# A change to a kernel

A Trainium2 kernel in raw Bass for eight cores. Each change is traced through the code before it is run; then its result is given, and at the end why.

## The inputs

From the reference program:

~~~python
D_MODEL = 4096
BATCH = 4
SEQ = 4096
DEPTH = 1
MIX_WIDTH = D_MODEL
HEAD_DIM = 128
A_WIDTH = MIX_WIDTH // 2
A_HEADS = A_WIDTH // HEAD_DIM
A_KEY_DIM = 128
A_KEY_WIDTH = A_HEADS * A_KEY_DIM
B_WIDTH = MIX_WIDTH - A_WIDTH
B_GROUP_DIM = 128
B_GROUPS = B_WIDTH // B_GROUP_DIM
GMLP_CHUNK = 128
GLA_CHUNK = 64
IN_COLS = 2 * A_KEY_WIDTH + 2 * A_WIDTH + 2 * B_WIDTH
D_FF = ((8 * D_MODEL + 3 * 256 - 1) // (3 * 256)) * 256
PLE_DIM = 256
EPS = 1e-6
kernel_name = "hymba_hgrn2_gmlp_hybrid"
def setup_inputs(seed: int = 0) -> dict:
    key = jax.random.key(seed)
    ks = jax.random.split(key, 20)
    nrm = jax.random.normal
    f32 = jnp.float32
    def gain(k, shape):
        return 1.0 + 0.01 * nrm(k, shape, f32)
    return {
        "x": nrm(ks[0], (BATCH, SEQ, D_MODEL), f32),
        "p": nrm(ks[1], (DEPTH, BATCH, SEQ, PLE_DIM), f32),
        "pre_mix_w": gain(ks[2], (DEPTH, D_MODEL)),
        "w_in": nrm(ks[3], (DEPTH, D_MODEL, IN_COLS), f32) * D_MODEL ** -0.5,
        "lb_param": nrm(ks[4], (DEPTH + 1, A_KEY_WIDTH), f32) * 0.5,
        "a_norm_w": gain(ks[5], (DEPTH, A_WIDTH)),
        "gmlp_ln_w": gain(ks[6], (DEPTH, B_WIDTH)),
        "gmlp_ln_b": 0.01 * nrm(ks[7], (DEPTH, B_WIDTH), f32),
        "w_spatial": nrm(ks[8], (DEPTH, B_GROUPS, GMLP_CHUNK, GMLP_CHUNK), f32) * GMLP_CHUNK ** -0.5,
        "b_spatial": gain(ks[9], (DEPTH, B_GROUPS, GMLP_CHUNK)),
        "w_out": nrm(ks[10], (DEPTH, MIX_WIDTH, D_MODEL), f32) * MIX_WIDTH ** -0.5,
        "post_mix_w": gain(ks[11], (DEPTH, D_MODEL)),
        "pre_ffn_w": gain(ks[12], (DEPTH, D_MODEL)),
        "w_gate": nrm(ks[13], (DEPTH, D_MODEL, D_FF), f32) * D_MODEL ** -0.5,
        "w_up": nrm(ks[14], (DEPTH, D_MODEL, D_FF), f32) * D_MODEL ** -0.5,
        "w_down": nrm(ks[15], (DEPTH, D_FF, D_MODEL), f32) * D_FF ** -0.5,
        "post_ffn_w": gain(ks[16], (DEPTH, D_MODEL)),
        "w_ple": nrm(ks[17], (DEPTH, PLE_DIM, D_MODEL), f32) * PLE_DIM ** -0.5,
        "w_ple_gate": nrm(ks[18], (DEPTH, D_MODEL, D_MODEL), f32) * D_MODEL ** -0.5,
        "post_ple_w": gain(ks[19], (DEPTH, D_MODEL)),
    }
~~~

## The kernel

This version passes the check below. Parts that the changes do not touch are left out, as marked.

~~~python
import numpy as np
import concourse.bass as bass
import concourse.mybir as mybir
from contextlib import ExitStack
from concourse.bass_utils import run_bass_kernel_spmd
F32, BF16 = mybir.dt.float32, mybir.dt.bfloat16
AF = mybir.ActivationFunctionType
ALU = mybir.AluOpType
AX = mybir.AxisListType
D = 4096
KC = 32
T = 1024
# ... lines 13 to 15 left out
NP = NJ // 2
NG = 2 * (NP - 2)
ND = KC // 2
NT = NG + 2 * ND
# ... lines 20 to 23 left out
SIGNALS = {
    "pe": {"setup": "cols resones wt rst bias", "rstd": "hones mones xones fones tones", "proj": "proj", "front": "vT kT",
           "score": "score", "update": "us", "out_a": "o oones", "value": "v", "gmlp": "u z", "mix_out": "out",
           "ramp": "ramp pramp", "mixer": "ga up", "product": "P", "down": "dn", "gate": "pg pl"},
# ... lines 28 to 37 left out
class Count:
    def __init__(self, nc, es, engine):
        self.of, self.n, self.at, self.dry = {}, {}, {}, True
        for name, things in SIGNALS[engine].items():
            sem = es.enter_context(nc.semaphore(f"{engine}_{name}"))
# ... lines 43 to 47 left out
    def inc(self, thing, *key):
        name, sem = self.of[thing]
        self.n[name] = self.n.get(name, 0) + 1
        self.at[(thing,) + key] = self.n[name]
        return sem, 1
    def when(self, thing, *key):
        return self.sem(thing), 0 if self.dry else self.at[(thing,) + key]
class Landings:
    def __init__(self, nc, es, name, n):
        self.sems = [es.enter_context(nc.semaphore(f"{name}_landed{i}")) for i in range(n)]
        self.i, self.at, self.dry = 0, {}, True
    def restart(self):
        self.i, self.dry = 0, False
    def inc(self, *key):
        n = len(self.sems)
        self.at[key] = (self.sems[self.i % n], 16 * (self.i // n + 1))
        self.i += 1
        return self.at[key][0], 16
    def when(self, *key):
        return (self.sems[0], 0) if self.dry else self.at[key]
class Dry:
    def then_inc(self, sem, n):
        return self
# ... lines 71 to 78 left out
    def wait_ge(self, sem, value):
        if self.seen.get(sem.name, 0) < value:
            self.e.wait_ge(sem, value)
            self.seen[sem.name] = value
class Ticks:
# ... lines 84 to 87 left out
    def tick(self, n=1):
        while n and self.todo:
            flow, i = self.todo[0]
            if i == flow.steps:
                self.todo.pop(0)
                continue
# ... lines 94 to 99 left out
def build(NB=2, NPB=2, chunks=CHUNKS):
# ... lines 101 to 110 left out
    w_up = din("w_up", [NJ, 128, 4096])
    w_down = din("w_down", [KC, 128, NJ * 128])
    w_pg = din("w_pg", [KC, 128, 34 * 128])
    vecs_a = din("vecs_a", [112, 128])
    vecs_b = din("vecs_b", [128, 128])
    lnb_row = din("lnb_row", [1, 2048])
    b_sp = din("b_spatial", [1, 2048])
    w_sp = din("w_spatial", [16, 128, 128])
    y = nc.dram_tensor("y", [NB, 2, KC, 128, 512], F32, kind="ExternalOutput").ap()
    def scratch(name, shape, dt=F32):
        return nc.dram_tensor(name, shape, dt).ap()
    mixd = scratch("mixd", [2, KC, 128, 512])
    x1d = scratch("x1d", [2, KC, 128, 512])
    actd = scratch("actd", [NP, 128, 2048], BF16)
    accd = scratch("accd", [2, KC, 128, 512])
    ffd = scratch("ffd", [2, KC, 128, 512])
    td = scratch("td", [2, KC, 128, 512])
    x2d = scratch("x2d", [2, KC, 128, 512])
    rsd = scratch("rsd", [1, 2048])
    wmtd = scratch("wmtd", [128, 2048], BF16)
    biasd = scratch("biasd", [128, 2048])
    sd = scratch("sd", [128, 2048])
    with ExitStack() as es:
        def sb(name, shape, dt):
            return es.enter_context(nc.sbuf_tensor(name, shape, dt))
        ra_sb = sb("ra", [128, 64 * 512], BF16)
        rb_sb = sb("rb", [128, 64 * 512], BF16)
        wk_sb = sb("wk", [128, 77 * 512], BF16)
        cols = sb("cols", [128, 240], F32)
        lbc = sb("lbc", [128, 16], F32)
        oml = sb("oml", [128, 16], F32)
        ident = sb("ident", [128, 128], BF16)
        onesf = sb("onesf", [128, 128], F32)
        mask64 = sb("mask64", [64, 64], F32)
        st = sb("st", [128, 112], F32)
        psum = [es.enter_context(nc.psum_tensor(f"ps{i}", [128, 512], F32)) for i in range(8)]
        pe, dve, act, pool = (Count(nc, es, n) for n in ("pe", "dve", "act", "pool"))
        wl, ld, sto = (Landings(nc, es, n, k) for n, k in (("w", 8), ("load", 40), ("store", 40)))
        block = es.enter_context(nc.Block())
        W0 = 128
        def uv(u, n, dt=BF16):
            big, o = (ra_sb, 0) if u < 64 else (rb_sb, 64) if u < W0 else (wk_sb, W0)
            ap = big[:, (u - o) * 512:(u - o + n) * 512]
            return ap.bitcast(F32) if dt is F32 else ap
        def W(i):
            return W0 + i
        def R(i):
            return 64 * i
        def F(u):
            return uv(u, 2, F32)
        def slab(r, kc, half):
            return uv(R(r) + kc * 2 + half, 1)
        def pbf(i):
            return psum[i][:].bitcast(BF16)
        Sv = uv(W(69), 8, F32).rearrange("p (h v) -> p h v", v=128)
        identf = uv(W(62), 1, F32)[:, 0:128]
        MA, MB, XA, XB = (F(W(u)) for u in (61, 63, 65, 67))
        MACC, XACC = (MA, MB), (XA, XB)
        AC = [F(W(u)) for u in (44, 46, 73, 75)]
        EV = [F(W(u)) for u in (48, 50, 52, 54, 56, 58, 69, 71, 73, 75)]
        EP = [F(W(u)) for u in (45, 47, 49, 51, 53, 55, 57, 59, 73, 75)]
        anw = cols[:, 96:112]
        def wmix(k):
            return cols[:, k:k + 1]
        def wffn(k):
            return cols[:, 32 + k:33 + k]
        def wpmix(k):
            return cols[:, 112 + k:113 + k]
        def wpffn(k):
            return cols[:, 144 + k:145 + k]
        def wpple(k):
            return cols[:, 176 + k:177 + k]
        def stage(g):
            return 0 if g < NG else 1 + (g - NG) // ND
        def pair(g):
            return (g - NG) % ND
        def plain(g):
            return g >= NG and pair(g) == 0
# ... lines 189 to 191 left out
        def plan(stage, key, ap, u0, nu, nk, ncols):
            wat[stage + key] = len(wseq)
# ... lines 194 to 204 left out
        for bk in range(NB):
# ... lines 206 to 230 left out
            for g in range(NG):
# ... lines 232 to 234 left out
            for g in range(NG, NT):
                j0, nj = chunks[stage(g) - 1]
# ... lines 237 to 253 left out
        def operands(s, bk):
            rh, rc = (NPB + bk) % 2, 1 - (NPB + bk) % 2
            if s == 0:
                return quarters(rc), [sixteen(rh, i) for i in (1, 2, 3, 0)]
            if s == 1:
                return ([sixteen(*a) for a in ((rh, 3), (rh, 1), (rh, 2), (rc, 2))],
                        [sixteen(*a) for a in ((rc, 3), (rc, 0), (rh, 0), (rc, 1))])
            return ([sixteen(*a) for a in ((rh, 1), (rc, 0), (rh, 0), (rh, 2))],
                    [sixteen(*a) for a in ((rc, 3), (rc, 2), (rh, 3), (rc, 1))])
        def weight_sums(g, bk):
            if (g if stage(g) == 0 else g + 1) % 2 == 0:
                return [uv(W(16 + 4 * i), 4).rearrange("p (a n) -> p a n", n=512) for i in range(3)]
            return [operands(stage(g), bk)[0][1][:, 4 * i:4 * i + 4, :] for i in range(3)]
# ... lines 267 to 272 left out
        def wview(i):
            _, u0, nu, nk, ncols = wseq[i]
# ... lines 275 to 312 left out
        for bk in range(NB):
# ... lines 314 to 316 left out
        class Norm1:
# ... lines 318 to 325 left out
            def load(self, q, i):
                half, ps, kc = self.seq[i]
                j = i - len(self.bufs)
                if j >= 0:
                    _, pj, kj = self.seq[j]
                    if pj:
                        q.wait_ge(*dve.when("h", self.s, j))
                    elif kj:
# ... lines 334 to 337 left out
            def sync(self, q, i):
                nb = len(self.bufs)
                if i == 0:
                    self.gates[0](q)
                    for j in range(nb - 1):
                        self.load(q, j)
                i = self.at[i][0]
                if i is not None and i + nb - 1 < len(self.seq):
                    self.load(q, i + nb - 1)
            def scalar(self, q, i):
# ... lines 348 to 359 left out
                elif kc == 0:
# ... lines 361 to 375 left out
            def vector(self, q, i):
# ... lines 377 to 386 left out
                elif ps:
# ... lines 388 to 393 left out
        class Setup:
# ... lines 395 to 399 left out
            def sync(self, q, i):
# ... lines 401 to 406 left out
                elif i == 6:
# ... lines 408 to 414 left out
                elif i == 11:
# ... lines 416 to 424 left out
            def tensor(self, q, i):
# ... lines 426 to 433 left out
                elif i == 5:
# ... lines 435 to 437 left out
                elif 7 <= i <= 10:
# ... lines 439 to 447 left out
            def vector(self, q, i):
# ... lines 449 to 452 left out
                elif 1 <= i <= 4:
                    q.wait_ge(*pe.when("wt", i - 1))
                    q.e.tensor_copy(self.wmt[:, (i - 1) * 512:i * 512], psum[4][:]).then_inc(*dve.inc("wmt", i - 1))
                elif i == 5:
                    q.wait_ge(*pe.when("rst"))
                    q.e.tensor_copy(self.rsc[0:16, 128:256], psum[4][0:16, 0:128]).then_inc(*dve.inc("rsr"))
                elif 7 <= i <= 10:
# ... lines 460 to 462 left out
        class Last:
# ... lines 464 to 467 left out
            def load(self, q, k):
# ... lines 469 to 479 left out
            def sync(self, q, i):
                k = i // 2
                if i == 0:
                    self.sync_gate(q)
                    for j in range(len(self.sets)):
                        self.load(q, j)
                if i % 2:
# ... lines 487 to 489 left out
                    if k + len(self.sets) < KC:
                        self.load(q, k + len(self.sets))
# ... lines 492 to 510 left out
        class Sum1:
# ... lines 512 to 515 left out
            def load(self, q, i):
# ... lines 517 to 522 left out
            def sync(self, q, i):
# ... lines 524 to 529 left out
                if i < len(HALVES):
                    self.load(q, i)
# ... lines 532 to 542 left out
        class Sum2:
# ... lines 544 to 549 left out
            def load(self, q, i):
# ... lines 551 to 560 left out
            def sync(self, q, i):
                n = (i - 1) // 2
                if i == 0:
# ... lines 564 to 568 left out
                    self.load(q, 0)
                    self.load(q, 1)
                elif i % 2:
# ... lines 572 to 575 left out
                elif n + 2 < len(HALVES):
                    self.load(q, n + 2)
# ... lines 578 to 591 left out
        class FinA:
# ... lines 593 to 595 left out
            def load(self, q, k):
# ... lines 597 to 600 left out
            def sync(self, q, i):
                if i == 0:
# ... lines 603 to 609 left out
                    for k in range(5):
                        self.load(q, k)
                else:
# ... lines 613 to 615 left out
                    if k + 5 < KC:
                        self.load(q, k + 5)
# ... lines 618 to 722 left out
        for bk in range(NB - 1):
# ... lines 724 to 730 left out
        def tensor_program(e):
            q = Waits(e)
            bg = Ticks(lambda f, i: f.tensor(q, i))
            def use(*key):
                i = wat[key]
                q.wait_ge(*wl.when(i))
# ... lines 737 to 828 left out
            for bk in range(NB):
# ... lines 830 to 981 left out
                for half in range(2):
                    rb = [take() for _ in first]
# ... lines 984 to 993 left out
                for _, i in first:
# ... lines 995 to 1008 left out
                def product(g, i):
# ... lines 1010 to 1012 left out
                    (b11, b12, b21, b22), (t1, t2, t3, t4) = operands(stage(g), bk)
                    X, Q, Y = psum[g % 2][:], psum[2 + g % 2][:], psum[4 + g % 2][:]
                    if i == 1:
                        if g > 1:
                            q.wait_ge(*dve.when("c", bk, g - 2, 12))
                        out, tok, new = X, b11, True
                    elif i == 7:
# ... lines 1020 to 1022 left out
                        q.wait_ge(*dve.when("T3", bk, stage(g)))
                        out, tok, new = Q, t3, True
                    elif i == 6:
                        q.wait_ge(*act.when("r", bk, g, 1))
                        q.wait_ge(*dve.when("S2", bk, g))
                        q.wait_ge(*dve.when("T2", bk, stage(g)))
                        out, tok, new = X, t2, False
                    elif i == 2:
                        if g > 1:
                            q.wait_ge(*dve.when("c", bk, g - 2, 11))
                        out, tok, new = Y, b21, True
                    elif i == 5:
                        q.wait_ge(*act.when("r", bk, g, 2))
                        q.wait_ge(*dve.when("T1", bk, stage(g)))
                        out, tok, new = X, t1, False
                    elif i == 3:
                        q.wait_ge(*act.when("r", bk, g, 3))
                        q.wait_ge(*dve.when("S4", bk, g))
                        out, tok, new = X, b22, False
                    else:
                        q.wait_ge(*dve.when("c", bk, g, 22))
                        q.wait_ge(*dve.when("T4", bk, stage(g)))
                        out, tok, new = Q, t4, False
                    for k in range(16):
                        if i in (1, 2):
                            w = raw0[:, k + (16 if i == 2 else 0), :]
                        elif i in (7, 4):
                            w = raw1[:, k + (16 if i == 4 else 0), :]
                        else:
                            w = chunk_of({6: s2, 5: s1, 3: s4}[i], k)
                        ins = e.matmul(out, w, tok[:, k, :], start=(new and k == 0), stop=(k == 15), skip_group_check=True)
                    ins.then_inc(*pe.inc("P", bk, g, i))
                    done_with(i0, "P", bk, g, 2)
                    done_with(i1, "P", bk, g, 4)
                def eight(g):
                    raws = [use("mm", bk, "raw", g, v) for v in range(2)]
                    b11, b12, b21, b22 = operands(stage(g), bk)[0]
                    for c, b, lo, hi, seen in ((11, 4 + g % 2, b11, b21, 11), (21, 2 + g % 2, b11, b21, 21),
                                               (12, g % 2, b12, b22, 12), (22, 6, b12, b22, 22)):
                        view, i = raws[c // 10 - 1]
                        if c < 22:
                            q.wait_ge(*dve.when("c", bk, g - 2, seen))
                        for k in range(KC):
                            if k % 16 == 0:
                                q.wait_ge(*ld.when("act", bk, stage(g), k // 16, c % 10 - 1))
                            ins = e.matmul(psum[b][:], view[:, k, :], (lo if k < 16 else hi)[:, k % 16, :], start=(k == 0),
                                           stop=(k == KC - 1))
                        ins.then_inc(*pe.inc("P", bk, g, c))
                        done_with(i, "P", bk, g, c)
                product(0, 1)
                for g in range(NT):
                    if plain(g):
                        eight(g)
                        product(g + 1, 1)
                        continue
                    for i in ORDER:
                        if i > 1:
                            product(g, i)
                        elif g + 1 < NT and not plain(g + 1):
                            product(g + 1, 1)
                banks = [6, 7, 4, 5, 0, 1, 2, 3]
                freed[6] = [(dve, "c", bk, NG + ND, 22)]
                for g in (NT - 2, NT - 1):
                    freed[g % 2] = [(dve, "c", bk, g, 12)]
                    freed[2 + g % 2] = [(dve, "c", bk, g, 21)]
                    freed[4 + g % 2] = [(dve, "c", bk, g, 11)]
                j0, nj = chunks[2]
                for d in range(KC):
                    view, i = use("mm", bk, "dn", d)
                    for half in range(2):
                        b = take()
                        bank_of["dn", bk, 2, d, half] = b
                        for k in range(nj):
                            if half and d == KC - 1 and k == nj // 2:
                                stat(MA, "f", 0, (dve, "fsum", bk, 0, KC - 1))
                            if d == 0 and half == 0 and k % 2 == 0:
                                q.wait_ge(*ld.when("act", bk, 3, k // 2))
                            ins = e.matmul(psum[b][:], view[:, k, :], uv(act_unit(bk, k // 2) + 2 * half + k % 2, 1),
                                           start=(k == 0), stop=(k == nj - 1))
                        ins.then_inc(*pe.inc("dn", bk, 2, d, half))
                        give(b, dve, "dn", bk, 2, d, half)
                    done_with(i, "dn", bk, 2, d, 1)
                pT = uv(W(69), 4).rearrange("p (k t) -> p k t", t=1024)
                first = [use("pg", bk, "pg", d) for d in range(RG)]
                def per_layer(view, d, half):
                    b = take()
                    bank_of["pl", bk, d, half] = b
                    q.wait_ge(*wl.when("p", bk))
# ... lines 1111 to 1115 left out
                for half in range(2):
                    rb = [take() for _ in first]
# ... lines 1118 to 1162 left out
        def scalar_program(e):
# ... lines 1164 to 1169 left out
            for half in range(2):
                for k in range(KC):
# ... lines 1172 to 1176 left out
                    else:
                        if k > 3:
                            q.wait_ge(*dve.when("ressum", half, k - 3))
                        elif half:
# ... lines 1181 to 1242 left out
            for bk in range(NB):
# ... lines 1244 to 1274 left out
                for g in range(16):
                    for half in range(2):
# ... lines 1277 to 1279 left out
                        elif bk == 0:
# ... lines 1281 to 1294 left out
                def state(H, c):
# ... lines 1296 to 1300 left out
                    elif H.half:
                        q.wait_ge(*dve.when("S", bk, H.u - 1, 7))
                    elif bk == 0:
# ... lines 1304 to 1358 left out
                    e.activation(slab(rc, k, half), xb, AF.Copy, scale=wffn(k)).then_inc(*act.inc("h2", bk, half, k))
                    e.activation(XACC[half] if k == 0 else mb, xb, AF.Square).then_inc(*act.inc("xsq", bk, half, k))
                for k in range(KC):
                    norm2(0, k)
                    if k == 4:
                        rstd(MB, "m", 1)
                rstd(XA, "x", 0)
                norm2(1, 0)
                norm2(1, 1)
                def first_silu(half):
                    for j in range(RJ):
                        q.wait_ge(*dve.when("rampr", bk, half, 2 * j))
                        e.activation(EV[2 * j], EV[2 * j], AF.Silu).then_inc(*act.inc("rsilu", bk, half, j))
                first_silu(0)
                for k in range(2, KC):
                    norm2(1, k)
                rstd(XB, "x", 1)
                first_silu(1)
                for half in range(2):
                    q.wait_ge(*dve.when("ga", bk, RJ, half))
                    e.activation(EV[2 * half], EV[2 * half], AF.Silu).then_inc(*act.inc("silu", bk, "one", half))
                def partial(g, n, i):
                    q.wait_ge(*pe.when("P", bk, g, i))
                    if g > NG + 1:
                        q.wait_ge(*sto.when("acc", bk, stage(g - 2), *tile_of(g - 2, {1: 11, 2: 21, 3: 22}[n])))
                    elif g > 1:
                        q.wait_ge(*dve.when("a", bk, g // 2 + 1, {1: 11, 2: 21, 3: 22}[n]))
                    else:
                        q.wait_ge(*dve.when("a", bk, "one", 1))
                    if g == 1 and n == 3:
                        q.wait_ge(*sto.when("act", bk, 1))
                    e.activation(EV[4 * (g % 2) + n - 1], psum[g % 2][:], AF.Copy).then_inc(*act.inc("r", bk, g, n))
                def silu(g, quarter, n):
                    if g % 2 == 0 and g < NG:
                        t = EV[n]
# ... lines 1394 to 1404 stand in the diff
                        partial(g + 1, 1, 1)
                    silu(g, 22, 2)
                    silu(g, 12, 3)
                    silu(g, 21, 1)
                for c in (22, 12):
                    q.wait_ge(*sto.when("acc", bk, 2, *tile_of(NT - 1, c)))
                q.wait_ge(*dve.when("cs", bk, NT - 1, 21))
                for i in range(2 * KC):
                    d, half = i // 2, i % 2
                    if i == 2 * KC - 1:
                        rstd(MA, "f", 0)
                    o = F(R(rc) + 2 * d) if half == 0 else EV[i % 6]
                    q.wait_ge(*dve.when("dn", bk, 2, d, half))
                    if i > 5:
                        q.wait_ge(*dve.when("fsum", bk, i % 2, (i - 4) // 2))
                    if d == 0:
                        q.wait_ge(*dve.when("x1", bk, 2 * KC - 1))
                    e.activation(MACC[half] if d == 0 else EV[6 + i % 4], o, AF.Square).then_inc(
                        *act.inc("fsq", bk, half, d))
                rstd(MB, "f", 1)
                n = 0
                def summed(d, half):
                    return dve.when("gsum", bk, d, half) if d else act.when("tsq", bk, half, 0)
                def sigmoid(d, half, pool_):
                    nonlocal n
                    e1, e2 = pool_[n % len(pool_)], pool_[(n + 1) % len(pool_)]
                    n += 2
                    q.wait_ge(*pe.when("pg" if d >= RG else "pramp", *((bk, d, half) if d >= RG else (bk, half))))
                    if (bk, d, half) in reuse:
                        pd, ph = reuse[bk, d, half]
                        q.wait_ge(*sto.when("t", bk, ph, pd))
                        q.wait_ge(*summed(pd, ph))
                    e.activation(e1, psum[bank_of["pg", bk, d, half]][:], AF.Sigmoid).then_inc(*act.inc("sig", bk, d, half))
                    return e1, e2
# ... lines 1439 to 1488 left out
        def vector_program(e):
# ... lines 1490 to 1592 left out
            for bk in range(NB):
# ... lines 1594 to 1683 left out
                for j in range(KC):
                    for half in range(2):
# ... lines 1686 to 1695 left out
                        elif half and j == 0:
# ... lines 1697 to 1738 left out
                def weight_sum(g):
# ... lines 1740 to 1745 left out
                    elif g == 1:
                        q.wait_ge(*pe.when("up", bk, RJ, 1))
                    else:
                        q.wait_ge(*pe.when("P", bk, g - 2, 22 if plain(g - 2) else 4))
                    q.wait_ge(*wl.when(i1))
                    e.tensor_tensor(s1, a21, a22, ALU.add).then_inc(*dve.inc("S1", bk, g))
                    q.wait_ge(*wl.when(i0))
# ... lines 1753 to 1757 left out
                (b11, b12, b21, b22), (t1, t2, t3, t4) = operands(0, bk)
                q.wait_ge(*act.when("h2", bk, 1, KC - 1))
                q.wait_ge(*act.when("h2", bk, 0, KC - 1))
                e.tensor_tensor(t1, b12, b11, ALU.subtract).then_inc(*dve.inc("T1", bk, 0))
                q.wait_ge(*pool.when("xsum", bk, 1, KC - 1))
                e.tensor_tensor(t3, b22, b12, ALU.subtract).then_inc(*dve.inc("T3", bk, 0))
                q.wait_ge(*dve.when("T1", bk, 0))
                e.tensor_tensor(t2, b22, t1, ALU.subtract).then_inc(*dve.inc("T2", bk, 0))
# ... lines 1766 to 1784 left out
                e.tensor_tensor(t4, b21, t2, ALU.subtract).then_inc(*dve.inc("T4", bk, 0))
                bg.add(sum1[bk])
                def quarter(g, c, tile, acc, half):
# ... lines 1788 to 1799 left out
                        e.tensor_tensor(t, ps, t, ALU.add).then_inc(*dve.inc("c", *key))
                        q.wait_ge(*dve.when("c", *key))
                        e.tensor_tensor(t, t, XACC[half], ALU.mult).then_inc(*dve.inc("cs", *key))
                    if g % 2:
                        p = g // 2 + 2
                        if c == 11:
                            q.wait_ge(*sto.when("act", bk, p - 1))
                            if p == 2:
                                q.wait_ge(*sto.when("act", bk, 0))
                        q.wait_ge(*act.when("silu", bk, g - 1, c))
                        q.wait_ge(*dve.when("c" if c == 12 else "cs", *key))
                        e.tensor_tensor(staged(p, c // 10 - 1, half), EV[tile], t, ALU.mult).then_inc(*dve.inc("a", bk, p, c))
                def down_quarter(g, c, tile, acc):
                    key, t, ps = (bk, g, c), EV[4 * (g % 2) + tile], psum[acc][:]
                    if c == 12 or plain(g):
                        if g > NG + 1:
                            q.wait_ge(*sto.when("acc", bk, stage(g - 2), *tile_of(g - 2, c)))
                        else:
                            q.wait_ge(*dve.when("a", bk, NP - 1, c))
                        if stage(g) == 1:
                            e.tensor_copy(t, ps).then_inc(*dve.inc("c", *key))
                        else:
                            q.wait_ge(*ld.when("acc", bk, g, c))
                            e.tensor_tensor(t, ps, AC[tile], ALU.add).then_inc(*dve.inc("c", *key))
                    else:
                        q.wait_ge(*act.when("r", bk, g, tile + 1))
                        e.tensor_tensor(t, ps, t, ALU.add).then_inc(*dve.inc("c", *key))
                        if stage(g) == 2:
                            q.wait_ge(*ld.when("acc", bk, g, c))
                            q.wait_ge(*dve.when("c", *key))
                            e.tensor_tensor(t, t, AC[tile], ALU.add).then_inc(*dve.inc("cs", *key))
                for g in range(NT):
                    if plain(g):
                        weight_sum(g + 1)
                        (b11, b12, b21, b22), (t1, t2, t3, t4) = operands(stage(g), bk)
                        q.wait_ge(*pe.when("P", bk, g - 1, 4))
                        for k in range(2):
                            for half in range(2):
                                q.wait_ge(*ld.when("act", bk, stage(g), k, half))
                        e.tensor_tensor(t1, b12, b11, ALU.subtract).then_inc(*dve.inc("T1", bk, stage(g)))
                        e.tensor_tensor(t3, b22, b12, ALU.subtract).then_inc(*dve.inc("T3", bk, stage(g)))
                        q.wait_ge(*dve.when("T1", bk, stage(g)))
                        e.tensor_tensor(t2, b22, t1, ALU.subtract).then_inc(*dve.inc("T2", bk, stage(g)))
                        q.wait_ge(*dve.when("T2", bk, stage(g)))
                        e.tensor_tensor(t4, b21, t2, ALU.subtract).then_inc(*dve.inc("T4", bk, stage(g)))
                        for c, tile, b in ((11, 0, 4 + g % 2), (21, 1, 2 + g % 2), (12, 3, g % 2), (22, 2, 6)):
                            q.wait_ge(*pe.when("P", bk, g, c))
                            down_quarter(g, c, tile, b)
                        continue
                    for c, i, tile, b in ((11, 2, 0, 4 + g % 2), (22, 5, 2, 2 + g % 2), (12, 3, 3, g % 2), (21, 4, 1, 2 + g % 2)):
                        q.wait_ge(*pe.when("P", bk, g, i))
                        if stage(g):
                            down_quarter(g, c, tile, b)
                        else:
                            quarter(g, c, tile, b, c % 10 - 1)
                        if c == 22:
                            if g + 1 < NT and not plain(g + 1):
                                weight_sum(g + 1)
                            bg.tick(1)
                    if g == NG - 1:
                        bg.all()
                for c in (11, 22, 12, 21):
                    q.wait_ge(*sto.when("acc", bk, 2, *tile_of(NT - 1, c)))
                stg = EV[0:6]
                for i in range(2 * KC):
                    d, half = i // 2, i % 2
                    t = stg[i % 6]
                    if i == 2 * KC - 1:
                        add_up(0)
                    q.wait_ge(*pe.when("dn", bk, 2, d, half))
                    q.wait_ge(*ld.when("accf", bk, i))
                    o = F(R(rc) + 2 * d) if half == 0 else t
                    e.tensor_tensor(o, psum[bank_of["dn", bk, 2, d, half]][:], t, ALU.add).then_inc(
                        *dve.inc("dn", bk, 2, d, half))
                    if d:
                        todo.append((MACC[half], EV[6 + i % 4], "fsum", "fsq", (bk, half, d - 1) if d > 1 else None,
                                     (bk, half, d)))
# ... lines 1877 to 1946 left out
        def pool_program(e):
# ... lines 1948 to 1961 left out
            def load(i):
# ... lines 1963 to 1965 left out
                e.dma_start(out=uv(u0, nu)[:, 0:nk * ncols], in_=ap).then_inc(*wl.inc(i))
            q.wait_ge(*dve.when("ressum", 0, KC - 1))
            for s in range(NPB):
                for n, i in enumerate(stage_w["pre", s]):
                    load(i)
                    if s == 0 and n == 3:
                        setup.gpsimd(q, 0)
            for bk in range(NB):
                rh = (NPB + bk) % 2
                rc = 1 - rh
                for n, i in enumerate(stage_w["vu", bk]):
                    if n == 4 and bk == 0:
                        q.wait_ge(*dve.when("S", "p", NPB * 32 - 1, 3))
                    load(i)
                for i in stage_w["hd", bk]:
                    load(i)
                ring = stage_w["mm", bk]
                raw0 = KC + 2 * RJ + 2
                for n, i in enumerate(ring):
                    if raw0 + 4 <= n < raw0 + 2 * NT and not plain((n - raw0) // 2 - 2):
# ... lines 1986 to 1988 left out
                    elif n == raw0 + 2 * NT:
                        q.wait_ge(*dve.when("S4", bk, NT - 2))
                    elif n == raw0 + 2 * NT + 1:
                        q.wait_ge(*pe.when("P", bk, NT - 1, 4))
                        q.wait_ge(*dve.when("S4", bk, NT - 1))
                    elif n == raw0 + 2 * NT + 3:
                        q.wait_ge(*dve.when("cs", bk, NT - 1, 21))
                    load(i)
# ... lines 1997 to 2005 left out
                for n, i in enumerate(ring[:RG]):
                    if n == RG - 1:
                        q.wait_ge(*pe.when("dn", bk, len(chunks) - 1, KC - 1, 1))
                    load(i)
# ... lines 2010 to 2012 left out
                e.dma_start(out=uv(W(69), 4), in_=pin[bk]).then_inc(*wl.inc("p", bk))
# ... lines 2014 to 2020 left out
                for i in ring[RG:]:
                    load(i)
        def sync_program(e):
# ... lines 2024 to 2039 left out
            for bk in range(NB):
# ... lines 2041 to 2082 left out
                def x_load(half, k):
                    xb, mb = (EV[k % 8], None) if half == 0 else (
                        F(R(rh) + 32 + 4 * (k % 8)), F(R(rh) + 34 + 4 * (k % 8)))
                    if half == 0:
                        if k > 7:
                            q.wait_ge(*act.when("xsq", bk, 0, k - 8))
                            q.wait_ge(*act.when("h2", bk, 0, k - 8))
                        elif k == 0:
                            q.wait_ge(*dve.when("msum", bk, 0, KC - 1))
                            q.wait_ge(*dve.when("msum", bk, 1, KC - 1))
                            for j in range(KC - 5, KC):
                                q.wait_ge(*sto.when("mix", bk, 1, j))
                    else:
                        if k > 7:
                            q.wait_ge(*act.when("xsq", bk, 1, k - 8))
                            if k > 8:
                                q.wait_ge(*pool.when("xsum", bk, 1, k - 8))
                        else:
                            q.wait_ge(*pool.when("xsum", bk, 0, 17 + 2 * k))
                    e.dma_start(out=xb, in_=x[bk, half, k]).then_inc(*ld.inc("nx", bk, half, k))
                    if half:
                        q.wait_ge(*sto.when("mix", bk, 1, k))
                        e.dma_start(out=mb, in_=mixd[1, k]).then_inc(*ld.inc("nm", bk, k))
                for half in range(2):
                    for k in range(7):
                        x_load(half, k)
                    for k in range(7, KC):
                        x_load(half, k)
                bg.add(sum1[bk])
                def act_store(p):
                    if p < 2:
                        q.wait_ge(*dve.when("ramp", bk, 1, 1))
                    if p:
                        for c in (11, 12, 21, 22) if p > 1 else ():
                            q.wait_ge(*dve.when("a", bk, p, c))
# ... lines 2118 to 2130 stand in the diff
                def acc_load(g, c, tile):
                    d, half = tile_of(g, c)
                    if g == NG + ND:
                        q.wait_ge(*sto.when("x1", bk, 1, KC - 1))
                        q.wait_ge(*sto.when("act", bk, NP - 1))
                    q.wait_ge(*sto.when("acc", bk, 1, d, half))
                    e.dma_start(out=AC[tile], in_=accd[half, d]).then_inc(*ld.inc("acc", bk, g, c))
                def acc_store(g, c, tile):
                    d, half = tile_of(g, c)
                    q.wait_ge(*dve.when("cs" if stage(g) == 2 and c != 12 and not plain(g) else "c", bk, g, c))
                    e.dma_start(out=accd[half, d], in_=EV[4 * (g % 2) + tile]).then_inc(*sto.inc("acc", bk, stage(g), d, half))
                act_store(0)
                act_store(1)
                for g in range(NT):
# ... lines 2145 to 2160 stand in the diff
                            last_act_load(p)
                    if g < NG:
                        if g % 2:
                            act_store(g // 2 + 2)
                        continue
                    tiles = ((11, 0), (21, 1), (12, 3), (22, 2)) if plain(g) else ((11, 0), (22, 2), (12, 3), (21, 1))
                    if g == NG + ND:
                        for c, tile in tiles:
                            acc_load(g, c, tile)
                    for c, tile in tiles:
                        acc_store(g, c, tile)
                        if stage(g) == 2 and g + 1 < NT:
                            acc_load(g + 1, c, tile)
                stg = EV[0:6]
                def last_acc_load(i):
                    d, half = i // 2, i % 2
                    if i == 0:
                        for c in (11, 22, 12, 21):
                            q.wait_ge(*sto.when("acc", bk, 2, *tile_of(NT - 2, c)))
                    elif i in (4, 5):
                        q.wait_ge(*sto.when("acc", bk, 2, *tile_of(NT - 1, 11 if i == 4 else 21)))
                    elif i > 5:
                        dp, hp = (i - 6) // 2, i % 2
                        if hp:
                            q.wait_ge(*sto.when("ff", bk, 1, dp))
                            q.wait_ge(*act.when("fsq", bk, 1, dp))
                        else:
                            q.wait_ge(*dve.when("dn", bk, 2, dp, 0))
                    q.wait_ge(*sto.when("acc", bk, 2, d, half))
                    e.dma_start(out=stg[i % 6], in_=accd[half, d]).then_inc(*ld.inc("accf", bk, i))
                for i in range(4):
                    last_acc_load(i)
                for i in range(2 * KC):
                    d, half = i // 2, i % 2
                    q.wait_ge(*dve.when("dn", bk, 2, d, half))
# ... lines 2196 to 2199 left out
                def q_load(half, k):
# ... lines 2201 to 2212 left out
                    elif half and k > 7:
                        q.wait_ge(*pool.when("qh", bk, 1, k - 8))
                    elif half:
# ... lines 2216 to 2247 left out
                    for half in range(2):
                        t_store(d, half, pool_)
                        bg.tick(3 if last else 5)
                bg.all()
                if last:
                    pool_ = EP[6:10]
                    n = 0
                    for half in range(2):
                        for d in range(nd, KC):
                            t_store(d, half, pool_)
                            if half:
                                bg.tick(8)
                        if half == 0:
                            bg.add(fin_a)
                    bg.all()
                    def y_load(k):
                        x2, t = F(R(rh) + 4 * (k % 16)), F(R(rh) + 4 * (k % 16) + 2)
                        if k == 0:
                            q.wait_ge(*pe.when("pg", bk, KC - 1, 1))
                        if k > 15:
                            q.wait_ge(*sto.when("y", bk, 1, k - 16))
                        q.wait_ge(*sto.when("x2", bk, k))
                        e.dma_start(out=x2, in_=x2d[1, k]).then_inc(*ld.inc("fx", bk, k))
                        q.wait_ge(*sto.when("t", bk, 1, k))
                        e.dma_start(out=t, in_=td[1, k]).then_inc(*ld.inc("ft", bk, k))
                    for k in range(16):
                        y_load(k)
                    for k in range(KC):
                        q.wait_ge(*dve.when("fa", bk, 1, k))
                        e.dma_start(out=y[bk, 1, k], in_=F(R(rh) + 4 * (k % 16))).then_inc(*sto.inc("y", bk, 1, k))
                        if k + 16 < KC:
                            y_load(k + 16)
            for b in range(NB):
                for half in range(2):
                    for k in range(KC):
                        q.wait_ge(*sto.when("y", b, half, k))
        programs = (tensor_program, vector_program, scalar_program, pool_program, sync_program)
        counts = (pe, dve, act, pool, wl, ld, sto)
        for program in programs:
            program(Dry())
        for count in counts:
            count.restart()
        @block.tensor
        def _(e):
            tensor_program(e)
        @block.vector
        def _(e):
            vector_program(e)
        @block.scalar
        def _(e):
            scalar_program(e)
        @block.gpsimd
        def _(e):
            pool_program(e)
        @block.sync
        def _(e):
            sync_program(e)
    return nc
def blocks_t(a):
    n = a.shape[0] // T
    return np.ascontiguousarray(a.reshape(n, 2, 512, KC, 128).transpose(0, 1, 3, 4, 2))
def col_blocks(w):
    k, n = w.shape
    return np.ascontiguousarray(w.reshape(k // 128, 128, n // 128, 128).transpose(2, 1, 0, 3)).reshape(n // 128, 128, k)
def make_in_maps(inputs, NB, NPB, ncores, seq):
    g = lambda k: np.ascontiguousarray(np.asarray(inputs[k], dtype=np.float32))
    x = g("x")
    p = g("p")[0]
    w_in = g("w_in")[0]
    vecs_a = np.concatenate([g("pre_mix_w")[0].reshape(32, 128), g("pre_ffn_w")[0].reshape(32, 128),
                             g("lb_param").reshape(32, 128), g("a_norm_w")[0].reshape(16, 128)], 0)
    vecs_b = np.concatenate([g("post_mix_w")[0].reshape(32, 128), g("post_ffn_w")[0].reshape(32, 128),
                             g("post_ple_w")[0].reshape(32, 128), g("gmlp_ln_w")[0].reshape(16, 128),
                             g("gmlp_ln_b")[0].reshape(16, 128)], 0)
    w_v = w_in[:, 10240:].reshape(4, 8, 128, 4, 512).transpose(3, 0, 2, 1, 4)
# ... lines 2323 to 2331 left out
    NT = NB * T
    nhalf = seq // NT
    for c in range(ncores):
        b, hf = divmod(c, nhalf)
        m = dict(shared)
        m["x"] = blocks_t(x[b, hf * NT:(hf + 1) * NT])
        m["p"] = np.ascontiguousarray(p[b, hf * NT:(hf + 1) * NT].reshape(NB, T, 2, 128).transpose(0, 3, 2, 1)
# ... lines 2339 to 2341 left out
        else:
            m["xp"] = blocks_t(x[b, hf * NT - NPB * T:hf * NT])
        maps.append(m)
    return maps
def kernel(**inputs):
    NB, NPB = 2, 2
# ... lines 2348 to 2356 left out
~~~

## The check

Each version is built for the chip and then run in the instruction-level simulator with its race detector on. The run must end, and the outputs must be finite and agree with the reference within bounds. A version can fail by a data race, a semaphore race, a deadlock, NaN or inf, wrong values, a read of memory that it has not written, or a refusal by the build. The simulator fills memory that was never written with NaN and refuses most reads of bytes that still belong to an earlier tile. The race detector takes semaphore waits and drains, with what follows from them, as order. Queue order serves between TensorE's matmuls and transposes, except in the row-tile case below; on another engine it does not order a compute instruction's write after an earlier compute instruction's read, whatever the distance. It also counts as data races, when nothing orders them, two engines on one PSUM bank and 32-partition quadrant, reads included; two matmuls from different row tiles of one tiling mode into one bank and quadrant; and two Pool instructions in which different Q7 cores both read or both write the same 16 partitions, the cores being counted from each operand's start partition. A wait on an engine's compute instruction covers its earlier compute instructions. Most reads of SBUF or PSUM bytes last written under another tensor's name are refused, padding included.

## Change 1, to the kernel above

~~~diff
--- before.py
+++ after.py
@@ -1394,11 +1394,34 @@
                         q.wait_ge(*dve.when("c" if quarter == 12 else "cs", bk, g, quarter))
                         e.activation(t, t, AF.Silu).then_inc(*act.inc("silu", bk, g, quarter))
                 partial(0, 1, 1)
+                def act_load(s, kh, half, b):
+                    p0 = 16 * (s - 1) + 8 * kh
+                    for p in range(p0, p0 + 8):
+                        q.wait_ge(*sto.when("act", bk, p))
+                    e.dma_start(out=b.rearrange("p (k v) n -> p k (v n)", v=2),
+                                in_=actd[p0:p0 + 8, :, half * 1024:(half + 1) * 1024].rearrange("k p n -> p k n")).then_inc(
+                        *ld.inc("act", bk, s, kh, half))
                 for g in range(NT):
                     if plain(g):
                         partial(g + 1, 1, 1)
                         continue
                     partial(g, 2, 6)
+                    if g + 1 < NT and plain(g + 1):
+                        n11, n12, n21, n22 = operands(stage(g + 1), bk)[0]
+                        if g == NG - 1:
+                            act_load(1, 0, 0, n11)
+                            act_load(1, 1, 0, n21)
+                            partial(g, 3, 5)
+                            act_load(1, 0, 1, n12)
+                            q.wait_ge(*pe.when("P", bk, g, 3))
+                            act_load(1, 1, 1, n22)
+                        else:
+                            act_load(2, 0, 0, n11)
+                            act_load(2, 1, 0, n21)
+                            act_load(2, 0, 1, n12)
+                            partial(g, 3, 5)
+                            act_load(2, 1, 1, n22)
+                        continue
                     silu(g, 11, 0)
                     partial(g, 3, 5)
                     if g + 1 < NT and not plain(g + 1):
@@ -2118,13 +2141,6 @@
                         if p == 1:
                             q.wait_ge(*dve.when("a", bk, "one", 1))
                     e.dma_start(out=actd[p], in_=uv(W(69 if p == 1 else 73), 4)).then_inc(*sto.inc("act", bk, p))
-                def act_load(s, kh, half, b):
-                    p0 = 16 * (s - 1) + 8 * kh
-                    for p in range(p0, p0 + 8):
-                        q.wait_ge(*sto.when("act", bk, p))
-                    e.dma_start(out=b.rearrange("p (k v) n -> p k (v n)", v=2),
-                                in_=actd[p0:p0 + 8, :, half * 1024:(half + 1) * 1024].rearrange("k p n -> p k n")).then_inc(
-                        *ld.inc("act", bk, s, kh, half))
                 def last_act_load(p):
                     q.wait_ge(*sto.when("act", bk, ND * 2 + p))
                     e.dma_start(out=uv(act_unit(bk, p), 4), in_=actd[ND * 2 + p]).then_inc(*ld.inc("act", bk, 3, p))
@@ -2145,16 +2161,7 @@
                     bg.tick(1)
                     if g == NG - 1:
                         bg.all()
-                    if g + 1 < NT and plain(g + 1):
-                        (b11, b12, b21, b22), _ = operands(stage(g + 1), bk)
-                        for i, kh, half, b in (((7, 0, 0, b11), (6, 1, 0, b21), (5, 0, 1, b12), (3, 1, 1, b22)) if g == NG - 1
-                                               else ((1, 0, 0, b11), (7, 1, 0, b21), (6, 0, 1, b12), (2, 1, 1, b22))):
-                            if i == 1:
-                                q.wait_ge(*pe.when("P", bk, g - 1, 4))
-                            else:
-                                q.wait_ge(*pe.when("P", bk, g, i))
-                            act_load(stage(g + 1), kh, half, b)
-                    elif g == NT - 1:
+                    if g == NT - 1:
                         for p in range(chunks[2][1] // 2):
                             if p % 4 == 0:
                                 q.wait_ge(*pe.when("P", bk, g, (1, 7, 2)[p // 4]))
~~~

### Trace

1. The hunks, in the diff's order.
 - Hunk 1, scalar program: `act_load` is now defined there. It waits on `sto` "act", issues `e.dma_start` from ACT and increments `ld` with key ("act", bk, s, kh, half).
 - Same hunk, loop over g: for a g whose successor is plain, four loads are interleaved with `partial(g, 2, 6)` and `partial(g, 3, 5)`, then `continue`. The buffers are n11, n21, n12, n22 of the next stage, in `ra`/`rb`.
 - Hunk 2, sync program: `act_load` is removed.
 - Hunk 3, sync program: the block of four loads goes, with its waits on P(g,7), (g,6), (g,5), (g,3), or on P(g-1,4), P(g,7), (g,6), (g,2). The `elif g == NT - 1` becomes `if`.

2. Sizes. D_FF is ((32768 + 767) // 768) * 256 = 43 * 256 = 11008. The natural reading NJ = 86 gives NP = 43, NG = 82, ND = 16, NT = 114. The plain steps are g = 82 and 98, so the new block runs at g = 81 and g = 97 in each bk. That makes 8 loads per bk, and 16 over NB = 2.

3. Does `continue` lose work? At g = 81 and 97 the skipped items are `silu(g, 11, 0)`, the next `partial(g + 1, 1, 1)` and three more `silu` calls. `silu` guards its body with `if g % 2 == 0 and g < NG`, and both g are odd. The skipped `partial` is guarded by `not plain(g + 1)`. Partial n = 3 is issued inside both branches. Nothing is lost. The `elif` to `if` change is also neutral: at g = 113, g + 1 < NT is false.

4. Are the slots free when the ACT queue issues? At g = 81, stage 0 has t1 = (rh,1), t2 = (rh,2), t3 = (rh,3). n11 = (rh,3) is read by product 7, n21 = (rh,2) by product 6, and n12 = (rh,1) by product 5. n22 = (rc,2) overlaps parts of the stage 0 quarters that products 2 and 3 read.
 - n11 and n21 follow `partial(g, 2, 6)`, whose first line waits on P(g,6). n12 follows the P(g,5) wait. n22 follows `q.wait_ge(*pe.when("P", bk, g, 3))`.
 - "P" is alone on its semaphore ("product": "P"), so a later value covers earlier products. ORDER is left out; the removed sync waits (7, 6, 5, 3 and 1, 7, 6, 2) and the vector order 2, 5, 3, 4 fit 7, 6, 2, 5, 3, 4.

5. The same at g = 97, stage 1. n11 = (rh,1) is b12, which no product reads as tokens; `weight_sums` uses it for even g, here g = 96. P(97,6) comes after all of g = 96. For g = 97 itself, (g + 1) % 2 == 0, so its sums lie at W(16). n21 = (rh,0) is t3, read by product 7. n12 = (rc,0) is t2, read by product 6. n22 = (rh,2) is b21, read by product 2, which precedes product 5 in the inferred order. No race shows in the printed lines.

6. Is the DMA legal from ACT? ACT is an HWDGE issuer, no dtype is cast (actd and the slots are BF16), and the shapes are the old ones. The stores it waits for, p = 0..15 and 16..31, were issued at sync steps g = 2p - 3, at most 59. So those waits cannot block at g = 81 or 97. P(81,3) needs r(81,3), which `partial(g, 3, 5)` has already issued on the same queue. No local cycle.

7. Next, who counts the landing? `Landings.inc` does `self.at[key] = (self.sems[self.i % n], 16 * (self.i // n + 1))` and then `self.i += 1`. The instance is `ld` with n = 40. The number i is fixed by the order in which the Python runs, not by run time. The expected value is right only if every load with a smaller i on the same semaphore also lands, and no load with a larger i lands first.

8. What Python order results? `programs = (tensor_program, vector_program, scalar_program, pool_program, sync_program)` are traced in that order in the dry pass, and the `@block` functions stand in the same order after `restart()` sets i = 0. The whole scalar program, both bk included, is traced before the sync program starts.
 - Let S be the number of `ld` increments made before the act loads; any in the omitted lines of earlier programs or the scalar prologue only shift S. If nothing hidden stands between them, the 16 act loads get i = S..S+15. Sync's first load then gets S + 16.
 - Before the change these loads stood in sync's trace, where the numbers followed the sync queue's own issue order.

9. First trips by hand, with S = 0. Act loads: sems 0..15, value 16 each. Sync loads i = 16..39: sems 16..39, value 16, which is met. Sync load i = 40: sem 0, value 32. At run time its only contributor is that sync load itself, since the act load with i = 0 is issued only at g = 81 of bk 0. Sem 0 stands at 16, and a consumer waiting for 32 stays blocked. The same holds for i = 41..55 on sems 1..15.

10. Could a later sync load supply the missing 16? For i = 40 that would be i = 80, forty loads further on. In the `x_load` phase the ring is 8 deep: `if k > 7: q.wait_ge(*act.when("xsq", bk, 0, k - 8))`. The load of x tile k + 8 waits until ACT has squared tile k, and ACT must wait for tile k's landing. That consumer wait is in omitted lines, but the ACT reads `xb`, which the "nx" load fills. So sync cannot run 40 loads ahead.

11. Does a bad number necessarily fall there? Half 0 of `x_load` makes 32 consecutive increments unless omitted code intervenes. The 16 bad residues form one window out of 40, so 32 consecutive numbers hit at least 8 of them. Past the first forty, each hit expects one increment too many. Whatever the omitted setup and norm loads do, an "nx" wait in bk 0 is short by 16. Earlier loads would probably meet the shortage sooner.

12. The cycle: ACT waits for an "nx" landing; that value needs the act load, which stands later on the same ACT queue at g = 81. Sync waits for "xsq" from ACT. The vector's T1 waits on `act.when("h2", bk, 1, KC - 1)`, so the products do not advance either. No engine can free another.

13. Correction to step 6: the act loads' own waits are satisfiable, but the queue never reaches them. The counterpart, `ld.when("act", ...)` in `eight`, wants only 16 on a semaphore that a sync load may already have raised. That would be a stale read, but tensor work at g = 82 comes after the point where everything stops. The Trainium skill's DMA page warns that a wait on a semaphore shared by two in-flight DMAs can be met by the wrong one's increments. Here the shortage bites before that.

14. Weighing: the slot and product waits hold on the printed lines, and `continue` is harmless. The fault is the shared `ld` numbering, now fed by two queues whose trace order differs from their run order. It acts on every schedule, early in bk 0 at the latest. The forecast is a hang, with a semaphore-race report on the `ld` semaphores as the less likely first message.

Verdict before the run: it deadlocks (chance of passing: 4 in 100).

### Result

The version deadlocked.

~~~text
DeadlockException: Deadlock detected!
simulate(): machine quiescent with 5 timeline(s) still parked — deadlock:
  Core 0: DVE waits for ACT, ACT waits for SP, SP waits for DVE.
  Core 0: DVE is stuck at I-64506 (EventSemaphore, just before kernel.py:1534): act_setup (Sem135) is 23 and must be >= 24. ACT I-82544 (Activation, kernel.py:1182) would add 1, but comes 2 instructions after I-82542, where ACT is stuck; 45 more instructions would add to it.
  Core 0: ACT is stuck at I-82542 (EventSemaphore, just before kernel.py:1182): load_landed0 (Sem159) is 16 and must be >= 32. SP I-94290 (DMACopy, kernel.py:2055) would add 16, but comes 61 instructions after I-94229, where SP is stuck; 44 more instructions would add to it.
  Core 0: SP is stuck at I-94229 (EventSemaphore, just before kernel.py:2055): dve_setup (Sem115) is 27 and must be >= 38. DVE I-64508 (TensorTensor, kernel.py:1534) would add 1, but comes 2 instructions after I-64506, where DVE is stuck; 115 more instructions would add to it.
  Core 0: PL is stuck at I-91390 (EventSemaphore, just before kernel.py:1989): dve_setup (Sem115) is 27 and must be >= 37. DVE I-64508 (TensorTensor, kernel.py:1534) would add 1, but comes 2 instructions after I-64506, where DVE is stuck; 115 more instructions would add to it.
  Core 0: PE is stuck at I-54 (EventSemaphore, just before kernel.py:752): dve_setup (Sem115) is 27 and must be >= 37. DVE I-64508 (TensorTensor, kernel.py:1534) would add 1, but comes 2 instructions after I-64506, where DVE is stuck; 115 more instructions would add to it.
~~~

## Trying a fix

Steps 7 to 9 found it: ACT needs 32 on load_landed0, which holds 16. The next SP DMACopy giving 16 is 61 instructions past SP's own stop. The ACT-issued token loads need landing semaphores of their own; both printed consumers must wait on those.

~~~diff
--- before.py
+++ after.py
@@ -147,4 +147,5 @@
         pe, dve, act, pool = (Count(nc, es, n) for n in ("pe", "dve", "act", "pool"))
         wl, ld, sto = (Landings(nc, es, n, k) for n, k in (("w", 8), ("load", 40), ("store", 40)))
+        tokl = Landings(nc, es, "token", 4)
         block = es.enter_context(nc.Block())
         W0 = 128
@@ -1065,5 +1066,5 @@
                         for k in range(KC):
                             if k % 16 == 0:
-                                q.wait_ge(*ld.when("act", bk, stage(g), k // 16, c % 10 - 1))
+                                q.wait_ge(*tokl.when("act", bk, stage(g), k // 16, c % 10 - 1))
                             ins = e.matmul(psum[b][:], view[:, k, :], (lo if k < 16 else hi)[:, k % 16, :], start=(k == 0),
                                            stop=(k == KC - 1))
@@ -1401,5 +1402,5 @@
                     e.dma_start(out=b.rearrange("p (k v) n -> p k (v n)", v=2),
                                 in_=actd[p0:p0 + 8, :, half * 1024:(half + 1) * 1024].rearrange("k p n -> p k n")).then_inc(
-                        *ld.inc("act", bk, s, kh, half))
+                        *tokl.inc("act", bk, s, kh, half))
                 for g in range(NT):
                     if plain(g):
@@ -1859,5 +1860,5 @@
                         for k in range(2):
                             for half in range(2):
-                                q.wait_ge(*ld.when("act", bk, stage(g), k, half))
+                                q.wait_ge(*tokl.when("act", bk, stage(g), k, half))
                         e.tensor_tensor(t1, b12, b11, ALU.subtract).then_inc(*dve.inc("T1", bk, stage(g)))
                         e.tensor_tensor(t3, b22, b12, ALU.subtract).then_inc(*dve.inc("T3", bk, stage(g)))
@@ -2290,5 +2291,5 @@
                         q.wait_ge(*sto.when("y", b, half, k))
         programs = (tensor_program, vector_program, scalar_program, pool_program, sync_program)
-        counts = (pe, dve, act, pool, wl, ld, sto)
+        counts = (pe, dve, act, pool, wl, ld, tokl, sto)
         for program in programs:
             program(Dry())
~~~

The `ld` numbers again follow one queue. Each group of four token loads uses four semaphores once; the next group is issued after a product that follows the tensor engine's waits on all four, so reuse is ordered. The new risks are four more semaphores against the 256 on the core, of which some are reserved, a left-out waiter on the old keys, and a slot race hidden by the deadlock. The printed product waits make the last unlikely. Chance of passing: 86 in 100.

The patched version passed the check.

The run confirms that the setup stop is gone and that the token loads' slots and waits pass the check; the patched version was not run on a chip. The patch cures the fault and keeps the loads on ACT, at the price of four semaphores. That `ld` "again follow one queue" holds for the printed increments and rests on left-out lines for the others. The pass rules out "a left-out waiter on the old keys".

## Why change 1 failed

The code of `Landings.inc` gives the rule: a load's semaphore and value come from the order in which the Python runs, so a wait is right only if the loads numbered earlier on the same semaphore can also land by then, and none numbered later can land first. Before the change these loads stood in sync's own issue order, which kept the numbers true.

A chip would hang too: the semaphore values are in the program, and the Trainium skill's page on hangs names unsatisfiable waits as a cause.

The trace in hindsight. Steps 7 to 9 decided it: numbering by trace order, and a wait for a count that the queued loads could not yet supply.

Step 12 is false: "ACT waits for an "nx" landing" and "Sync waits for "xsq" from ACT". ACT stuck in the setup code, and SP waited for `dve_setup` from DVE, which waited for ACT. Step 6 is false for two stores: "issued at sync steps g = 2p - 3". `act_store(0)` and `act_store(1)` run before the loop; the bound 59 stands.

Step 9's S = 0 and step 10's consumer wait rested on left-out lines; the values fit S = 0, and the "nx" loads were not reached. Step 13's early-met wait was not run; the patched version lacks it, since `tokl` counts only the ACT loads.

To carry over. When a DMA moves to another engine's program, check whether its completion counter is numbered in the order the programs are traced. If other queues share that counter, compare each expected value with the increments that can really have landed by then.
